# A change to a kernel

A Trainium2 kernel in Tile for eight cores. Each change is traced through the code before it is run; then its result is given, and at the end why.

## The inputs

From the reference program:

~~~python
D_MODEL = 1024
BATCH = 1
SEQ = 1024
DEPTH = 1
D_MIX = D_MODEL
D_A = D_MIX // 2
D_B = D_MIX - D_A
HEAD_DIM = 64
N_GROUPS_A = D_A // HEAD_DIM
N_GROUPS_B = D_B // HEAD_DIM
K_SHORT = 3
K_CONFORMER = 31
K_FFN = 3
D_FF = 2816
D_IN = 3 * D_A + 2 * D_B
RMS_EPS = 1e-6
LN_EPS = 1e-5
kernel_name = "hybrid_shortconv_conformer_convffn_block"
_drawn_inputs = setup_float32
def setup_float32(seed: int = 0) -> dict:
    key = jax.random.key(0)
    ks = jax.random.split(key, 16)
    f32 = jnp.float32
    def nrm(k, shape, scale):
        return jax.random.normal(k, shape, f32) * scale
    return {
        "x": jax.random.normal(ks[0], (BATCH, SEQ, D_MODEL), f32),
        "norm_mix_g": 1.0 + nrm(ks[1], (DEPTH, D_MODEL), 0.05),
        "w_in": nrm(ks[2], (DEPTH, D_MODEL, D_IN), D_MODEL ** -0.5),
        "conv_a_w": nrm(ks[3], (DEPTH, K_SHORT, D_A), K_SHORT ** -0.5),
        "conv_b_w": nrm(ks[4], (DEPTH, K_CONFORMER, D_B), K_CONFORMER ** -0.5),
        "conv_b_b": nrm(ks[5], (DEPTH, D_B), 0.02),
        "ln_b_g": 1.0 + nrm(ks[6], (DEPTH, D_B), 0.05),
        "ln_b_b": nrm(ks[7], (DEPTH, D_B), 0.02),
        "w_out": nrm(ks[8], (DEPTH, D_MIX, D_MODEL), D_MIX ** -0.5),
        "norm_ffn_g": 1.0 + nrm(ks[9], (DEPTH, D_MODEL), 0.05),
        "w_gate": nrm(ks[10], (DEPTH, D_MODEL, D_FF), D_MODEL ** -0.5),
        "w_up": nrm(ks[11], (DEPTH, D_MODEL, D_FF), D_MODEL ** -0.5),
        "conv_ffn_w": nrm(ks[12], (DEPTH, K_FFN, D_FF), K_FFN ** -0.5),
        "w_down": nrm(ks[13], (DEPTH, D_FF, D_MODEL), D_FF ** -0.5),
        "norm_final_g": 1.0 + nrm(ks[14], (D_MODEL,), 0.05),
    }
def setup_float32(seed=0):
    import zlib
    import numpy as np
    out = dict(_drawn_inputs(seed))
    spreads = {}
    factors = {'conv_b_b': 4.19, 'ln_b_b': 7.642}
    for name, (base, spread) in spreads.items():
        noise = np.random.default_rng([zlib.crc32(name.encode()), seed]).standard_normal(out[name].shape)
        drawn = base * np.exp(spread * noise) if base else spread * noise
        out[name] = __import__('jax').numpy.asarray(drawn.astype(out[name].dtype))
    for name, factor in factors.items():
        out[name] = (out[name] * factor).astype(out[name].dtype)
    return out
def setup_inputs():
    return {k: jnp.asarray(v).astype(jnp.bfloat16) for k, v in setup_float32(0).items()}
~~~

## The kernel

This version passes the check below. Lines that stand in the diff are not repeated here, as marked.

~~~python
import concourse.bass as bass
from concourse import mybir
from concourse.libnrt import (
    TRN2_NUM_CORES_PER_NODE as NODE,
    PhysicalAddress,
    get_dma_mask_from_physical,
    logical_to_physical_core_id,
)
from concourse.kernels.custom_comms.operand import DstId, remote_transfer
BF = mybir.dt.bfloat16
F32 = mybir.dt.float32
ACT = mybir.ActivationFunctionType
ALU = mybir.AluOpType
S, D, DFF = 1024, 1024, 2816
HALO = 16
NT = 288
XP = 96
# ... lines 18 to 23 stand in the diff
        "conv_b_w": (None, None, "hbm"),
        "conv_b_b": (None, "hbm"),
        "w_gate": (None, None, "hbm"),
        "w_up": (None, None, "hbm"),
        "conv_ffn_w": (None, None, "hbm"),
        "w_down": (None, "hbm", None),
    }
def _phys(arm, r):
    lg = arm.logical - arm.logical % 8 + r
    return logical_to_physical_core_id(lg, arm.node_id_4 & 1, trn_type="TRN2")
def _split_engines(src, dsts, per):
    taken, masks = 0, []
    for d in dsts:
        free = get_dma_mask_from_physical(src, d) & ~taken
        mine = [e for e in range(16) if free >> e & 1][:per]
        assert len(mine) == per
        m = sum(1 << e for e in mine)
        taken |= m
        masks.append(m)
    return masks
def kernel(tc, ins, outs):
# ... lines 45 to 50 stand in the diff
        tc.tile_pool(name="wts", bufs=1) as wts,
        tc.tile_pool(name="act", bufs=1) as act,
# ... lines 53 to 58 stand in the diff
        xt = [act.tile([XP, D], BF, name=f"xt{j}") for j in range(3)]
        xo = act.tile([65, 2, D], BF, name="xo")
        wi = {s: wts.tile([128, KD, 256], BF, name=f"wi{s}") for s in range(5)}
        wo = wts.tile([128, 8, D], BF, name="wo")
        FC = [(0, 4), (4, 8), (8, 11)]
# ... lines 64 to 88 stand in the diff
        V.memset(onb[:], 1.0)
        onl = cst.tile([128, 128], BF, name="onl")
# ... lines 91 to 245 stand in the diff
                A.activation(th[:], gt[:], ACT.Tanh, scale=0.5)
                pv_ = proj(SEG_V, i)
                vr = wrk2.tile([128, NT], BF, name="vr")
                V.scalar_tensor_tensor(vr[:], pv_[:], 0.5, R[:], ALU.mult, ALU.mult)
                u = act.tile([128, NT + 4], BF, name=f"u{i}")
# ... lines 251 to 266 stand in the diff
                        PE.matmul(pu[32 * s:32 * s + 32, :], idb[:, 32 * g:32 * g + 32], U[i][:, s:s + NW],
                                  start=True, stop=True, tile_position=(0, 32 * s), skip_group_check=True)
                    if g % 2 == 0:
# ... lines 270 to 335 stand in the diff
                return XM[dt // 3][:, dt % 3, :]
            for dt in range(8):
# ... lines 338 to 367 stand in the diff
                    (m,) = _split_engines(me, [pp], 16)
# ... lines 369 to 447 stand in the diff
~~~

## The check

Each version is built for the chip and then run in the instruction-level simulator with its race detector on. The run must end, and the outputs must be finite and agree with the reference within bounds. A version can fail by a data race, a semaphore race, a deadlock, NaN or inf, wrong values, a read of memory that it has not written, or a refusal by the build. The simulator fills memory that was never written with NaN and refuses most reads of bytes that still belong to an earlier tile. Tile gives a tile its slot at its first write; tiles of one tag take their slots in the order in which the code first writes them, while other ready work may be reordered; a deadlock over slots is found when the kernel is built.

## Change 1, to the kernel above

~~~diff
--- before.py
+++ after.py
@@ -18,6 +18,7 @@
 NB = 130
 NF = 11
 KD = D // 128
+DQ = D // 4
 def input_shard_spec():
     return {
         "conv_a_w": (None, None, "hbm"),
@@ -45,6 +46,7 @@
     nc = tc.nc
     out = outs[0]
     PE, V, A, G, SP = nc.tensor, nc.vector, nc.scalar, nc.gpsimd, nc.sync
+    ET = mybir.EngineType
     I = {k: v for k, v in ins.items()}
     with (
         tc.tile_pool(name="cst", bufs=1) as cst,
@@ -53,6 +55,7 @@
         tc.tile_pool(name="wrk", bufs=3) as wrk,
         tc.tile_pool(name="wrk2", bufs=2) as wrk2,
         tc.psum_pool(name="psb", bufs=8) as psb,
+        tc.manual_schedule(engines={ET.SP, ET.PE, ET.Pool}),
     ):
         def bank(shape, dt=F32):
             return psb.tile(shape, dt, name="bank", tag="bank")
@@ -64,25 +67,25 @@
         wg = [wts.tile([128, KD, (b - a) * 128], BF, name=f"wg{a}") for a, b in FC]
         wu = [wts.tile([128, KD, (b - a) * 128], BF, name=f"wu{a}") for a, b in FC]
         wd = [wts.tile([128, (b - a), D], BF, name=f"wd{a}") for a, b in FC]
-        NV = 65
-        vrow = cst.tile([NV, 128], BF, name="vrow")
+        NVA, NVB = 16, 49
+        vrA = cst.tile([NVA, 128], BF, name="vrA")
+        vrB = cst.tile([NVB, 128], BF, name="vrB")
         cw = cst.tile([32, 256], BF, name="cw")
-        gfin = cst.tile([128, D], BF, name="gfin")
+        gfin = cst.tile([128, DQ], BF, name="gfin")
         mask = cst.tile([128, NB], F32, name="mask")
         zero_d = nc.inline_tensor(__import__("numpy").zeros((128, 1), dtype="float32"), name="zcol")
         A.preload_act_table_set("silu_and_others")
+        wz = cst.tile([128, 512], BF, name="wz")
+        V.memset(wz[:], 0.0)
         V.memset(xt[0][0:HALO, :], 0.0)
         V.memset(xt[2][64:XP, :], 0.0)
-        V.memset(xo[0:1, 0, :], 0.0)
-        V.memset(xo[64:65, 1, :], 0.0)
-        V.memset(cw[:], 0.0)
-        V.memset(mask[:], 1.0)
         idf = cst.tile([128, 128], F32, name="idf")
         G.memset(idf[:], 1.0)
         G.affine_select(out=idf[:], in_=idf[:], pattern=[[-1, 128]], compare_op=ALU.is_equal,
                         fill=0.0, base=0, channel_multiplier=1)
         idb = cst.tile([128, 128], BF, name="idb")
         V.tensor_copy(idb[:], idf[:])
+        V.memset(cw[:], 0.0)
         onf = cst.tile([128, 128], F32, name="onf")
         V.memset(onf[:], 1.0)
         onb = cst.tile([128, 128], BF, name="onb")
@@ -91,155 +94,130 @@
         V.memset(onl[:], 1.0 / 512)
         nhalf = cst.tile([128, 4], F32, name="nhalf")
         V.memset(nhalf[:], -0.5)
+        epl = cst.tile([1, 65], F32, name="epl")
+        V.memset(epl[:], 512 * 1e-5)
+        V.memset(mask[:], 1.0)
         w_in = I["w_in"][0].rearrange("(k p) (s h c) -> s h p k c", p=128, s=5, h=2)
-        w_out = I["w_out"][0].rearrange("(ab h j p) d -> ab h p j d", ab=2, h=2, j=2, p=128)
+        w_out = I["w_out"][0].rearrange("(b j p) d -> b p j d", b=4, p=128)
         x = I["x"][0]
         SEG_H, SEG_BG, SEG_CG, SEG_V, SEG_G = range(5)
-        def rows(vec, n):
-            return vec.rearrange("(o n) -> o n", n=n)
-        off = {}
-        o = 0
-        def vload(name, src, n):
-            nonlocal o
-            A.dma_start(out=vrow[o:o + n, :], in_=src)
-            off[name] = o
-            o += n
-        vload("gm", rows(I["norm_mix_g"][0], 128), 8)
-        vload("gf", rows(I["norm_ffn_g"][0], 128), 8)
-        for t in range(3):
-            vload(f"ca{t}", rows(I["conv_a_w"][0][t], 128), 2)
-        vload("cbb", rows(I["conv_b_b"][0], 128), 2)
-        for t in range(3):
-            vload(f"cf{t}", rows(I["conv_ffn_w"][0][t], 128), NF)
+        for arm in tc.SwitchCoreId([ET.SP], n=NODE):
+            r = arm.logical % 8
+            base = 256 * (r // 2) - HALO
+            for j in (1, 0, 2):
+                lo, hi = base + XP * j, base + XP * (j + 1)
+                a, b = max(lo, 0), min(hi, S)
+                SP.dma_start(out=xt[j][a - lo:b - lo, :], in_=x[a:b, :])
+        def rows(vec):
+            return vec.rearrange("(o n) -> o n", n=128)
+        def rows2(mat):
+            return mat.rearrange("t (o n) -> (t o) n", n=128)
+        A.dma_start(out=vrA[0:8, :], in_=rows(I["norm_mix_g"][0]))
         A.dma_start(out=cw[0:31, :], in_=I["conv_b_w"][0])
-        off["lg"], off["lb"] = o, o + 4
-        with tc.manual_schedule(engines={mybir.EngineType.SP}):
-            for arm in tc.SwitchCoreId([mybir.EngineType.SP], n=NODE):
-                r = arm.logical % 8
-                q, h = r // 2, r % 2
-                base = 256 * q - HALO
-                for j in range(3):
-                    lo, hi = base + XP * j, base + XP * (j + 1)
-                    a, b = max(lo, 0), min(hi, S)
-                    SP.dma_start(out=xt[j][a - lo:b - lo, :], in_=x[a:b, :])
-                lg = I["ln_b_g"][0].rearrange("(h j p) -> h j p", h=2, p=128)
-                lb = I["ln_b_b"][0].rearrange("(h j p) -> h j p", h=2, p=128)
-                for hh in range(2):
-                    src = h if hh == 0 else 1 - h
-                    SP.dma_start(out=vrow[off["lg"] + 2 * hh:off["lg"] + 2 * hh + 2, :], in_=lg[src])
-                    SP.dma_start(out=vrow[off["lb"] + 2 * hh:off["lb"] + 2 * hh + 2, :], in_=lb[src])
-                for s in (SEG_G, SEG_V, SEG_CG, SEG_H, SEG_BG):
-                    SP.dma_start(out=wi[s][:], in_=w_in[s, h])
-                b0 = 256 * q + 128 * h - 1
-                for a in range(2):
-                    lo = b0 + 65 * a
-                    c, d = max(lo, 0), min(lo + 65, S)
-                    SP.dma_start(out=xo[c - lo:d - lo, a, :], in_=x[c:d, :])
-                if r == 0:
-                    SP.dma_start(out=mask[:, 0:1], in_=zero_d[:])
-                if r == 7:
-                    SP.dma_start(out=mask[:, NB - 1:NB], in_=zero_d[:])
-                for ab in range(2):
-                    for hh in range(2):
-                        src = h if hh == 0 else 1 - h
-                        SP.dma_start(out=wo[:, ab * 4 + hh * 2:ab * 4 + hh * 2 + 2, :], in_=w_out[ab, src])
-            wgs = I["w_gate"][0].rearrange("(k p) c -> p k c", p=128)
-            wus = I["w_up"][0].rearrange("(k p) c -> p k c", p=128)
-            wds = I["w_down"][0].rearrange("(f p) d -> p f d", p=128)
-            for c, (a, b) in enumerate(FC):
-                SP.dma_start(out=wg[c][:], in_=wgs[:, :, a * 128:b * 128])
-                SP.dma_start(out=wu[c][:], in_=wus[:, :, a * 128:b * 128])
-            for c, (a, b) in enumerate(FC):
-                SP.dma_start(out=wd[c][:], in_=wds[:, a:b, :])
-            SP.dma_start(out=gfin[:], in_=I["norm_final_g"][:].partition_broadcast(128))
+        A.dma_start(out=vrA[8:14, :], in_=rows2(I["conv_a_w"][0]))
+        A.dma_start(out=vrA[14:16, :], in_=rows(I["conv_b_b"][0]))
+        for arm in tc.SwitchCoreId([ET.SP], n=NODE):
+            r = arm.logical % 8
+            q, h = r // 2, r % 2
+            for s in (SEG_G, SEG_V, SEG_H, SEG_CG, SEG_BG):
+                SP.dma_start(out=wi[s][:], in_=w_in[s, h])
+            b0 = 256 * q + 128 * h - 1
+            for a in range(2):
+                lo = b0 + 65 * a
+                c, d = max(lo, 0), min(lo + 65, S)
+                SP.dma_start(out=xo[c - lo:d - lo, a, :], in_=x[c:d, :])
+            if r == 0:
+                SP.dma_start(out=mask[:, 0:1], in_=zero_d[:])
+            if r == 7:
+                SP.dma_start(out=mask[:, NB - 1:NB], in_=zero_d[:])
+        offB = {"gf": 0, "lg": 8, "lb": 12, "cf0": 16, "cf1": 16 + NF, "cf2": 16 + 2 * NF}
+        SP.dma_start(out=vrB[8:12, :], in_=rows(I["ln_b_g"][0]))
+        SP.dma_start(out=vrB[12:16, :], in_=rows(I["ln_b_b"][0]))
+        SP.dma_start(out=vrB[0:8, :], in_=rows(I["norm_ffn_g"][0]))
+        SP.dma_start(out=vrB[16:49, :], in_=rows2(I["conv_ffn_w"][0]))
+        for b in (2, 3, 0, 1):
+            SP.dma_start(out=wo[:, 2 * b:2 * b + 2, :], in_=w_out[b])
+        wgs = I["w_gate"][0].rearrange("(k p) c -> p k c", p=128)
+        wus = I["w_up"][0].rearrange("(k p) c -> p k c", p=128)
+        wds = I["w_down"][0].rearrange("(f p) d -> p f d", p=128)
+        for c, (a, b) in enumerate(FC):
+            SP.dma_start(out=wg[c][:], in_=wgs[:, :, a * 128:b * 128])
+            SP.dma_start(out=wu[c][:], in_=wus[:, :, a * 128:b * 128])
+        for c, (a, b) in enumerate(FC):
+            SP.dma_start(out=wd[c][:], in_=wds[:, a:b, :])
+        for s in range(4):
+            SP.dma_start(out=gfin[32 * s:32 * s + 32, :],
+                         in_=I["norm_final_g"][DQ * s:DQ * s + DQ].partition_broadcast(32))
         CV = act.tile([128, 4, NB], BF, name="CV")
         YA = act.tile([128, 4, NB], BF, name="YA")
         HP = act.tile([128, KD, NB], BF, name="HP")
-        DR = act.tile([128, D], BF, name="DR")
-        res = act.tile([128, 2, 8, 512], BF, name="res")
-        G.memset(res[:].rearrange("p a b c -> p (a b c)").bitcast(F32), 0.0)
+        DR = act.tile([128, 2, 512], BF, name="DR")
+        res = act.tile([128, 4, 8, DQ], BF, name="res")
         with tc.collective(replica_groups=[list(range(8))],
-                           shared_outs=[CV[:], YA[:], HP[:], DR[:], res[:]], sems=6) as cc:
-            s_cv, s_ya, s_h, s_d, s_f0, s_f1 = cc.sems
-            pv = bank([128, 128], BF)
-            PE.transpose(pv[:, :NV], vrow[:], idb[:NV, :NV])
-            vec = cst.tile([128, NV], F32, name="vec")
-            V.tensor_copy(vec[:], pv[:, :NV])
-            def col(name, i):
-                return vec[:, off[name] + i:off[name] + i + 1]
+                           shared_outs=[CV[:], YA[:], HP[:], DR[:], res[:]], sems=9) as cc:
+            s_cv, s_ya, s_h, s_d0, s_d1, *s_f = cc.sems
+            pz = bank([128, 512])
+            for _ in range(7):
+                PE.matmul(pz[:], wz[:, 0:128], wz[:], start=True, stop=True, skip_group_check=True)
+            pv = bank([128, NVA], BF)
+            PE.transpose(pv[:], vrA[:], idb[:NVA, :NVA])
+            vA = cst.tile([128, NVA], F32, name="vA")
+            V.tensor_copy(vA[:], pv[:])
             xT = act.tile([128, KD, NT], BF, name="xT")
             ssq = act.tile([XP, 3], F32, name="ssq")
-            for j in range(3):
+            junk = act.tile([128, D], BF, name="junk")
+            pw = None
+            for n, j in enumerate((1, 0, 2)):
                 pt = bank([128, KD, XP], BF)
                 for k in range(KD):
                     PE.transpose(pt[:, k, :], xt[j][:, k * 128:(k + 1) * 128], idb[:XP, :XP])
                 V.tensor_tensor(xT[:, :, XP * j:XP * (j + 1)], pt[:],
-                                vec[:, off["gm"]:off["gm"] + 8].unsqueeze(2).to_broadcast([128, KD, XP]),
-                                ALU.mult)
-                junk = act.tile([128, D], BF, name="junk", tag="junk")
+                                vA[:, 0:8].unsqueeze(2).to_broadcast([128, KD, XP]), ALU.mult)
                 A.activation(junk[:XP, :], xt[j][:], ACT.Square, accum_out=ssq[:, j:j + 1])
+                if n == 0:
+                    pw = bank([128, 8, 8])
+                    for g in range(8):
+                        for s in range(4):
+                            PE.matmul(pw[32 * s:32 * s + 32, g, :], cw[:, 32 * g:32 * g + 32],
+                                      idb[0:32, s:s + 29:4], start=True, stop=True,
+                                      tile_position=(0, 32 * s), skip_group_check=True)
             ms = act.tile([XP, 3], F32, name="ms")
             V.tensor_scalar(ms[:], ssq[:], 1.0 / D, 1e-6, ALU.mult, ALU.add)
             rs = act.tile([XP, 3], F32, name="rs")
             G.tensor_tensor(rs[:], ms[:], nhalf[:XP, :3], ALU.pow)
-            pr = bank([128, NT])
-            for j in range(3):
-                dg = wrk2.tile([XP, XP], F32, name="dg")
-                V.tensor_scalar_mul(dg[:], idf[:XP, :XP], rs[:, j:j + 1])
-                PE.matmul(pr[:, XP * j:XP * (j + 1)], onf[:XP, :], dg[:], start=True, stop=True)
-            R = act.tile([128, NT], F32, name="R")
-            V.tensor_copy(R[:], pr[:])
-            R2 = act.tile([128, NT], F32, name="R2")
-            G.tensor_tensor(R2[:], R[:], R[:], ALU.mult)
-            pw = bank([128, 8, 8])
-            for g in range(8):
-                for s in range(4):
-                    PE.matmul(pw[32 * s:32 * s + 32, g, :], cw[:, 32 * g:32 * g + 32],
-                              idb[0:32, s:s + 29:4], start=True, stop=True, tile_position=(0, 32 * s),
-                              skip_group_check=True)
             m32 = cst.tile([128, 32], F32, name="m32")
             V.tensor_reduce(m32[:], idf[:].rearrange("p (j c) -> p c j", c=32), mybir.AxisListType.X, ALU.add)
             wst = cst.tile([128, 64], F32, name="wst")
-            V.tensor_copy(wst[:], pw[:].rearrange("p g k -> p (g k)"))
+            A.copy(wst[:], pw[:].rearrange("p g k -> p (g k)"))
             W4 = cst.tile([128, 64, 32], BF, name="W4")
-            G.tensor_tensor(W4[:], wst[:].unsqueeze(2).to_broadcast([128, 64, 32]),
-                            m32[:].unsqueeze(1).to_broadcast([128, 64, 32]), ALU.mult)
-            def token_rstd(nm, parts, scale, eps):
-                n = len(parts)
-                pc = bank([65, n, 2])
-                for m, (src, ch) in enumerate(parts):
-                    for a in range(2):
-                        for j in range(ch):
-                            PE.matmul(pc[:, m, a:a + 1], src[:, j, 65 * a:65 * a + 65], onb[:, 0:1],
-                                      start=(j == 0), stop=(j == ch - 1), skip_group_check=True)
-                ve = act.tile([65, 2], F32, name=f"ve_{nm}")
-                if n == 1:
-                    V.tensor_scalar(ve[:], pc[:, 0, :], scale, eps, ALU.mult, ALU.add)
-                else:
-                    mc = act.tile([65, 2], F32, name=f"mc_{nm}")
-                    V.tensor_scalar_mul(mc[:], pc[:, 0, :], scale)
-                    m2 = act.tile([65, 2], F32, name=f"m2_{nm}")
-                    V.tensor_tensor(m2[:], mc[:], mc[:], ALU.mult)
-                    vv = act.tile([65, 2], F32, name=f"vv_{nm}")
-                    V.scalar_tensor_tensor(vv[:], pc[:, 1, :], scale, m2[:], ALU.mult, ALU.subtract)
-                    V.tensor_scalar(ve[:], vv[:], 0.0, eps, ALU.max, ALU.add)
-                rc = act.tile([65, 2], F32, name=f"rc_{nm}")
-                G.tensor_tensor(rc[:], ve[:], nhalf[:65, 0:2], ALU.pow)
-                pb = bank([128, NB])
-                for a in range(2):
-                    dg = act.tile([65, 65], F32, name=f"dg_{nm}{a}")
-                    V.tensor_scalar_mul(dg[:], idf[:65, :65], rc[:, a:a + 1])
-                    PE.matmul(pb[:, 65 * a:65 * a + 65], onf[:65, :], dg[:], start=True, stop=True)
-                return pb
-            def proj(seg, i, lo=0, hi=NT):
+            for i in range(2):
+                G.tensor_tensor(W4[:, 32 * i:32 * i + 32, :],
+                                wst[:, 32 * i:32 * i + 32].unsqueeze(2).to_broadcast([128, 32, 32]),
+                                m32[:].unsqueeze(1).to_broadcast([128, 32, 32]), ALU.mult)
+            def proj(seg, i, lo=0, hi=NT, mid=None):
                 p = bank([128, NT])
                 for k in range(KD):
                     PE.matmul(p[:, lo:hi], wi[seg][:, k, 128 * i:128 * (i + 1)], xT[:, k, lo:hi],
                               start=(k == 0), stop=(k == KD - 1))
+                    if mid and k == 3:
+                        mid()
                 return p
+            NW = 286
+            u4 = act.tile([128, 8, NW], BF, name="u4")
+            Yt = act.tile([128, 4, 258], BF, name="Yt")
+            R = act.tile([128, NT], F32, name="R")
+            R2 = act.tile([128, NT], F32, name="R2")
             U = []
-            for i in range(2):
+            def gated(i):
                 pg = proj(SEG_G, i)
+                if i == 0:
+                    pr = bank([128, NT])
+                    for j in range(3):
+                        dg = wrk2.tile([XP, XP], F32, name="dg")
+                        V.tensor_scalar_mul(dg[:], idf[:XP, :XP], rs[:, j:j + 1])
+                        PE.matmul(pr[:, XP * j:XP * (j + 1)], onf[:XP, :], dg[:], start=True, stop=True)
+                    V.tensor_copy(R[:], pr[:])
+                    G.tensor_tensor(R2[:], R[:], R[:], ALU.mult)
                 gt = wrk2.tile([128, NT], BF, name="gt")
                 V.tensor_tensor(gt[:], pg[:], R[:], ALU.mult)
                 th = wrk2.tile([128, NT], BF, name="th")
@@ -251,16 +229,7 @@
                 G.memset(u[:, NT:], 0.0)
                 V.scalar_tensor_tensor(u[:, :NT], th[:], 1.0, vr[:], ALU.add, ALU.mult)
                 U.append(u)
-            Yt = act.tile([128, 4, 258], BF, name="Yt")
-            CA = []
-            for i in range(2):
-                pc = proj(SEG_CG, i, 14, 274)
-                ca = wrk2.tile([128, 260], F32, name="ca")
-                V.tensor_tensor(ca[:], pc[:, 14:274], R2[:, 14:274], ALU.mult)
-                CA.append(ca)
-            NW = 286
-            u4 = act.tile([128, 8, NW], BF, name="u4")
-            for i in range(2):
+            def replicate(i):
                 for g in range(4):
                     pu = bank([128, NW])
                     for s in range(4):
@@ -270,66 +239,109 @@
                         A.copy(u4[:, 4 * i + g, :], pu[:])
                     else:
                         V.tensor_copy(u4[:, 4 * i + g, :], pu[:])
-            CC = []
-            for i in range(2):
-                ph = proj(SEG_H, i, 14, 274)
-                ch = wrk2.tile([128, 260], BF, name="ch")
-                V.tensor_tensor(ch[:], ph[:, 14:274], CA[i][:], ALU.mult)
-                CC.append(ch)
-            for i in range(2):
+            def conv_b(i):
                 pc = bank([128, 258])
                 for k in range(8):
                     for g in range(4):
                         PE.matmul(pc[32 * g:32 * g + 32, :], W4[:, (4 * i + g) * 8 + k, :],
                                   u4[:, 4 * i + g, 4 * k:4 * k + 258], start=(k == 0), stop=(k == 7),
                                   tile_position=(0, 32 * g), skip_group_check=True)
-                A.activation(Yt[:, 2 + i, :], pc[:], ACT.Identity, bias=col("cbb", i))
+                A.activation(Yt[:, 2 + i, :], pc[:], ACT.Identity, bias=vA[:, 14 + i:15 + i])
             def pair_send(idx, dst, sem):
-                for arm in tc.SwitchCoreId([mybir.EngineType.Pool], n=NODE):
+                for arm in tc.SwitchCoreId([ET.Pool], n=NODE):
                     r = arm.logical % 8
                     h = r % 2
                     me, pa = _phys(arm, r), _phys(arm, r ^ 1)
                     masks = _split_engines(me, [me, me, pa, pa], 4)
                     tr = []
                     for t, (m, d) in enumerate(zip(masks, (me, me, pa, pa))):
-                        own = t < 2
                         a = PhysicalAddress.from_phys(d)
-                        blk = h if own else 1 - h
+                        blk = h if t < 2 else 1 - h
                         j = t % 2
                         tr.append(remote_transfer(
                             dst_ids=[DstId(rid=a.rid, pnc=a.pnc)], dma_engine_mask=m, remote_sem=sem.sem,
                             src=Yt[:, idx + j, 128 * blk:128 * blk + NB],
-                            dst=dst[:, (0 if own else 2) + j, :]))
+                            dst=dst[:, 2 * h + j, :]))
                     cc.remote_dma_fused(tr)
                 cc.wait_inc(sem, 16, acquire=[dst[:]])
+            C4 = [None, None]
+            HH = [None, None]
+            def a_h(i):
+                ph = proj(SEG_H, i, 14, 274)
+                hh = wrk2.tile([128, 260], F32, name="hh")
+                V.tensor_tensor(hh[:], ph[:, 14:274], R2[:, 14:274], ALU.mult)
+                HH[i] = hh
+            def a_cg(i, mid=None):
+                pc = proj(SEG_CG, i, 14, 274, mid)
+                ch = wrk2.tile([128, 260], BF, name="ch")
+                V.tensor_tensor(ch[:], pc[:, 14:274], HH[i][:], ALU.mult)
+                c1 = wrk2.tile([128, 258], F32, name="c1", tag="cx")
+                A.activation(c1[:], ch[:, 0:258], ACT.Copy, scale=vA[:, 8 + i:9 + i])
+                c2 = wrk2.tile([128, 258], F32, name="c2", tag="cy")
+                V.scalar_tensor_tensor(c2[:], ch[:, 1:259], vA[:, 10 + i:11 + i], c1[:], ALU.mult, ALU.add)
+                c3 = wrk2.tile([128, 258], F32, name="c3", tag="cx")
+                V.scalar_tensor_tensor(c3[:], ch[:, 2:260], vA[:, 12 + i:13 + i], c2[:], ALU.mult, ALU.add)
+                c4 = wrk2.tile([128, 258], F32, name="c4")
+                G.tensor_tensor(c4[:], c3[:], R[:, 15:273], ALU.mult)
+                C4[i] = c4
+            def a_bg(i):
+                pb = proj(SEG_BG, i, 15, 273)
+                V.tensor_tensor(Yt[:, i, :], pb[:, 15:273], C4[i][:], ALU.mult)
+            def col_sums(pc, m, src, ch, extra=None):
+                for a in range(2):
+                    for j in range(ch):
+                        PE.matmul(pc[:, m, a:a + 1], src[:, j, 65 * a:65 * a + 65], onb[:, 0:1],
+                                  start=(j == 0), stop=(j == ch - 1 and not extra), skip_group_check=True)
+                    if extra:
+                        PE.matmul(pc[:, m, a:a + 1], extra[:], onf[0:1, 0:1], start=False, stop=True,
+                                  skip_group_check=True)
+            def to_all(rc, nm):
+                pb = bank([128, NB])
+                for a in range(2):
+                    dg = act.tile([65, 65], F32, name=f"dg_{nm}{a}")
+                    V.tensor_scalar_mul(dg[:], idf[:65, :65], rc[:, a:a + 1])
+                    PE.matmul(pb[:, 65 * a:65 * a + 65], onf[:65, :], dg[:], start=True, stop=True)
+                return pb
+            gated(0)
+            gated(1)
+            replicate(0)
+            a_h(0)
+            replicate(1)
+            conv_b(0)
+            conv_b(1)
             pair_send(2, CV, s_cv)
-            for i in range(2):
-                c1 = wrk2.tile([128, 258], F32, name="c1", tag="cx")
-                V.tensor_scalar_mul(c1[:], CC[i][:, 0:258], col("ca0", i))
-                c2 = wrk2.tile([128, 258], F32, name="c2", tag="cy")
-                V.scalar_tensor_tensor(c2[:], CC[i][:, 1:259], col("ca1", i), c1[:], ALU.mult, ALU.add)
-                c3 = wrk2.tile([128, 258], F32, name="c3", tag="cx")
-                V.scalar_tensor_tensor(c3[:], CC[i][:, 2:260], col("ca2", i), c2[:], ALU.mult, ALU.add)
-                c4 = wrk2.tile([128, 258], F32, name="c4", tag="cy")
-                G.tensor_tensor(c4[:], c3[:], R[:, 15:273], ALU.mult)
-                pb = proj(SEG_BG, i, 15, 273)
-                V.tensor_tensor(Yt[:, i, :], pb[:, 15:273], c4[:], ALU.mult)
-            pair_send(0, YA, s_ya)
+            a_cg(0)
+            a_h(1)
             sq = act.tile([128, 4, NB], BF, name="sq")
             A.activation(sq[:], CV[:], ACT.Square)
+            pcl = bank([65, 2, 2])
             pst = bank([128, NB])
-            for j in range(4):
-                PE.matmul(pst[:], onl[:], CV[:, j, :], start=(j == 0), stop=(j == 3))
-            lr = token_rstd("ln", [(CV, 4), (sq, 4)], 1.0 / 512, 1e-5)
-            mu = act.tile([128, NB], F32, name="mu")
-            V.tensor_copy(mu[:], pst[:])
+            rcl = act.tile([65, 2], F32, name="rcl")
             cen = act.tile([128, 4, NB], BF, name="cen")
-            V.tensor_tensor(cen[:], CV[:], mu[:].unsqueeze(1).to_broadcast([128, 4, NB]), ALU.subtract)
-            nrm = act.tile([128, 4, NB], BF, name="nrm")
-            V.tensor_tensor(nrm[:], cen[:], lr[:].unsqueeze(1).to_broadcast([128, 4, NB]), ALU.mult)
-            YB = act.tile([128, 4, NB], BF, name="YB")
-            for j in range(4):
-                A.activation(YB[:, j, :], nrm[:, j, :], ACT.Silu, bias=col("lb", j), scale=col("lg", j))
+            def ln_stats():
+                col_sums(pcl, 0, CV, 4)
+                col_sums(pcl, 1, sq, 4, epl)
+                for j in range(4):
+                    PE.matmul(pst[:], onl[:], CV[:, j, :], start=(j == 0), stop=(j == 3), skip_group_check=True)
+                m2 = act.tile([65, 2], F32, name="m2")
+                A.activation(m2[:], pcl[:, 0, :], ACT.Square, scale=1.0 / 512)
+                ve = act.tile([65, 2], F32, name="ve")
+                V.scalar_tensor_tensor(ve[:], pcl[:, 1, :], 1.0 / 512, m2[:], ALU.mult, ALU.subtract)
+                G.tensor_scalar(rcl[:], ve[:], 1e-5, -0.5, ALU.max, ALU.pow)
+                mu = act.tile([128, NB], F32, name="mu")
+                A.copy(mu[:], pst[:])
+                V.tensor_tensor(cen[:], CV[:], mu[:].unsqueeze(1).to_broadcast([128, 4, NB]), ALU.subtract)
+            a_cg(1, ln_stats)
+            a_bg(0)
+            a_bg(1)
+            pair_send(0, YA, s_ya)
+            pvb = bank([128, NVB], BF)
+            PE.transpose(pvb[:], vrB[:], idb[:NVB, :NVB])
+            vB = cst.tile([128, NVB], F32, name="vB")
+            V.tensor_copy(vB[:], pvb[:])
+            def colB(name, i):
+                return vB[:, offB[name] + i:offB[name] + i + 1]
+            lr = to_all(rcl, "ln")
             DT = [(0, 3), (3, 6), (6, 8)]
             XM = [bank([128, b - a, NB]) for a, b in DT]
             def xm(dt):
@@ -338,30 +350,80 @@
                 for a in range(2):
                     PE.matmul(xm(dt)[:, 65 * a:65 * a + 65], xo[:, a, dt * 128:(dt + 1) * 128], idb[:65, :65],
                               start=(dt % 3 == 0 and a == 0), stop=False, skip_group_check=True)
-            for c in range(8):
+            nrm = act.tile([128, 4, NB], BF, name="nrm")
+            YB = act.tile([128, 4, NB], BF, name="YB")
+            for j in range(0, 4, 2):
+                V.tensor_tensor(nrm[:, j:j + 2, :], cen[:, j:j + 2, :],
+                                lr[:].unsqueeze(1).to_broadcast([128, 2, NB]), ALU.mult)
+            for j in range(4):
+                A.activation(YB[:, j, :], nrm[:, j, :], ACT.Silu, bias=colB("lb", j), scale=colB("lg", j))
                 for dt in range(8):
-                    y = YA[:, c, :] if c < 4 else YB[:, c - 4, :]
-                    PE.matmul(xm(dt), wo[:, c, dt * 128:(dt + 1) * 128], y, start=False, stop=(c == 7),
+                    PE.matmul(xm(dt), wo[:, 4 + j, dt * 128:(dt + 1) * 128], YB[:, j, :], start=False, stop=False,
                               skip_group_check=True)
             hT = act.tile([128, KD, NB], BF, name="hT")
             hs = act.tile([128, KD, NB], BF, name="hs")
             xr = act.tile([128, KD, NB], BF, name="xr")
             for b, (a, e) in enumerate(DT):
+                for j in range(4):
+                    for dt in range(a, e):
+                        PE.matmul(xm(dt), wo[:, j, dt * 128:(dt + 1) * 128], YA[:, j, :], start=False,
+                                  stop=(j == 3), skip_group_check=True)
                 V.tensor_tensor(hT[:, a:e, :], XM[b][:],
-                                vec[:, off["gf"] + a:off["gf"] + e].unsqueeze(2).to_broadcast([128, e - a, NB]),
-                                ALU.mult)
+                                vB[:, a:e].unsqueeze(2).to_broadcast([128, e - a, NB]), ALU.mult)
                 A.activation(hs[:, a:e, :], XM[b][:], ACT.Square)
             for b, (a, e) in enumerate(DT):
                 A.copy(xr[:, a:e, :], XM[b][:])
-            rf = token_rstd("ffn", [(hs, KD)], 1.0 / D, 1e-6)
+            ST = [act.tile([128, NF, 128], BF, name=f"st{b}") for b in range(2)]
             RF = act.tile([128, NB], F32, name="RF")
+            def chunk(f):
+                c = 0 if f < 4 else 1 if f < 8 else 2
+                return c, (f - FC[c][0]) * 128
+            def unit_mm(blk, f):
+                H = hT if blk == 0 else HP
+                c, fo = chunk(f)
+                p = bank([128, NB + 128])
+                for k in range(KD):
+                    PE.matmul(p[:, :NB], wg[c][:, k, fo:fo + 128], H[:, k, :], start=(k == 0), stop=(k == KD - 1),
+                              skip_group_check=True)
+                for k in range(KD):
+                    PE.matmul(p[:, NB:], wu[c][:, k, fo:fo + 128], H[:, k, 1:129], start=(k == 0),
+                              stop=(k == KD - 1), skip_group_check=True)
+                return p
+            def unit_el(blk, f, p):
+                if blk == 0:
+                    gs = wrk.tile([128, NB], BF, name="gs")
+                    V.tensor_tensor(gs[:], p[:, :NB], RF[:], ALU.mult)
+                else:
+                    gs = p
+                t1 = wrk.tile([128, 128], F32, name="t1")
+                A.activation(t1[:], gs[:, 1:129], ACT.Copy, scale=colB("cf1", f))
+                t2 = wrk.tile([128, 128], F32, name="t2")
+                V.scalar_tensor_tensor(t2[:], gs[:, 0:128], colB("cf0", f), t1[:], ALU.mult, ALU.add)
+                t3 = wrk.tile([128, 128], F32, name="t3")
+                V.scalar_tensor_tensor(t3[:], gs[:, 2:130], colB("cf2", f), t2[:], ALU.mult, ALU.add)
+                si = wrk.tile([128, 128], BF, name="si")
+                A.activation(si[:], t3[:], ACT.Silu)
+                if blk == 0:
+                    sr = wrk.tile([128, 128], BF, name="sr")
+                    G.tensor_tensor(sr[:], si[:], RF[:, 1:129], ALU.mult)
+                    si = sr
+                V.tensor_tensor(ST[blk][:, f, :], p[:, NB:], si[:], ALU.mult)
+            pend = [unit_mm(0, 0), unit_mm(0, 1)]
+            pcf = bank([65, 1, 2])
+            col_sums(pcf, 0, hs, KD)
+            vf = act.tile([65, 2], F32, name="vf")
+            V.tensor_scalar(vf[:], pcf[:, 0, :], 1.0 / D, 1e-6, ALU.mult, ALU.add)
+            rcf = act.tile([65, 2], F32, name="rcf")
+            G.tensor_tensor(rcf[:], vf[:], nhalf[:65, 0:2], ALU.pow)
+            pend += [unit_mm(0, 2), unit_mm(0, 3)]
+            rf = to_all(rcf, "ffn")
             V.tensor_tensor(RF[:], rf[:], mask[:], ALU.mult)
             hN = act.tile([128, KD, NB], BF, name="hN")
             for k in range(0, KD, 4):
                 G.tensor_tensor(hN[:, k:k + 4, :], hT[:, k:k + 4, :],
                                 RF[:].unsqueeze(1).to_broadcast([128, 4, NB]), ALU.mult)
             def partner_send(dst, src, sem):
-                for arm in tc.SwitchCoreId([mybir.EngineType.Pool], n=NODE):
+                for arm in tc.SwitchCoreId([ET.Pool], n=NODE):
                     r = arm.logical % 8
                     me, pp = _phys(arm, r), _phys(arm, r ^ 1)
                     a = PhysicalAddress.from_phys(pp)
@@ -369,79 +431,81 @@
                     cc.remote_dma(dst, src, remote_sem=sem, pid=a.pnc, routing_id=a.rid, dma_engine_mask=m)
                 cc.wait_inc(sem, 16, acquire=[dst])
             partner_send(HP[:], hN[:], s_h)
-            ST = [act.tile([128, NF, 128], BF, name=f"st{b}") for b in range(2)]
-            for blk in range(2):
-                H = hT if blk == 0 else HP
+            for f in range(NF):
+                unit_el(0, f, pend[f])
+                if f + 4 < NF:
+                    pend.append(unit_mm(0, f + 4))
+            for f in range(NF):
+                unit_el(1, f, unit_mm(1, f))
+            dp = act.tile([128, 2, 512], BF, name="dp")
+            for half, sem in ((0, s_d0), (1, s_d1)):
+                p = bank([128, 512])
                 for f in range(NF):
-                    c = 0 if f < 4 else 1 if f < 8 else 2
-                    fo = (f - FC[c][0]) * 128
-                    pg = bank([128, NB])
-                    for k in range(KD):
-                        PE.matmul(pg[:], wg[c][:, k, fo:fo + 128], H[:, k, :], start=(k == 0), stop=(k == KD - 1))
-                    pu = bank([128, 128])
-                    for k in range(KD):
-                        PE.matmul(pu[:], wu[c][:, k, fo:fo + 128], H[:, k, 1:129], start=(k == 0), stop=(k == KD - 1))
-                    if blk == 0:
-                        gs = wrk.tile([128, NB], BF, name="gs")
-                        V.tensor_tensor(gs[:], pg[:], RF[:], ALU.mult)
-                    else:
-                        gs = pg
-                    t1 = wrk.tile([128, 128], F32, name="t1")
-                    A.activation(t1[:], gs[:, 1:129], ACT.Copy, scale=col("cf1", f))
-                    t2 = wrk.tile([128, 128], F32, name="t2")
-                    V.scalar_tensor_tensor(t2[:], gs[:, 0:128], col("cf0", f), t1[:], ALU.mult, ALU.add)
-                    t3 = wrk.tile([128, 128], F32, name="t3")
-                    V.scalar_tensor_tensor(t3[:], gs[:, 2:130], col("cf2", f), t2[:], ALU.mult, ALU.add)
-                    si = wrk.tile([128, 128], BF, name="si")
-                    A.activation(si[:], t3[:], ACT.Silu)
-                    if blk == 0:
-                        sr = wrk.tile([128, 128], BF, name="sr")
-                        G.tensor_tensor(sr[:], si[:], RF[:, 1:129], ALU.mult)
-                        si = sr
-                    V.tensor_tensor(ST[blk][:, f, :], pu[:], si[:], ALU.mult)
-            def down(ps, st, half, start, stop):
-                for f in range(NF):
-                    c = 0 if f < 4 else 1 if f < 8 else 2
-                    PE.matmul(ps[:], st[:, f, :], wd[c][:, f - FC[c][0], 512 * half:512 * half + 512],
-                              start=(start and f == 0), stop=(stop and f == NF - 1), skip_group_check=True)
-            dp = act.tile([128, D], BF, name="dp")
-            for half in range(2):
-                p = bank([128, 512])
-                down(p, ST[1], half, True, True)
-                A.copy(dp[:, 512 * half:512 * half + 512], p[:])
-            partner_send(DR[:], dp[:], s_d)
-            E = []
-            fs = act.tile([128, 2], F32, name="fs")
-            for half in range(2):
-                p = bank([128, 512])
-                for j in range(4):
-                    PE.matmul(p[:, 128 * j:128 * j + 128], xr[:, 4 * half + j, 1:129], idb[:],
-                              start=(j == 0), stop=False, skip_group_check=True)
-                down(p, ST[0], half, False, False)
-                PE.matmul(p[:], idb[:], DR[:, 512 * half:512 * half + 512], start=False, stop=True,
-                          skip_group_check=True)
-                jk = act.tile([128, D], BF, name="jk", tag="junk")
-                A.activation(jk[:, :512], p[:], ACT.Square, accum_out=fs[:, half:half + 1])
-                E.append(p)
-            fm = act.tile([128, 1], F32, name="fm")
-            V.tensor_tensor(fm[:], fs[:, 0:1], fs[:, 1:2], ALU.add)
-            fe = act.tile([128, 1], F32, name="fe")
-            V.tensor_scalar(fe[:], fm[:], 1.0 / D, 1e-6, ALU.mult, ALU.add)
-            fr = act.tile([128, 1], F32, name="fr")
-            G.tensor_tensor(fr[:], fe[:], nhalf[:, 0:1], ALU.pow)
-            fin = act.tile([128, 2, 512], BF, name="fin")
-            for half, sem in ((0, s_f0), (1, s_f1)):
-                V.scalar_tensor_tensor(fin[:, half, :], E[half][:], fr[:], gfin[:, 512 * half:512 * half + 512],
-                                       ALU.mult, ALU.mult)
-                for arm in tc.SwitchCoreId([mybir.EngineType.Pool], n=NODE):
+                    c, fo = chunk(f)
+                    PE.matmul(p[:], ST[1][:, f, :], wd[c][:, fo // 128, 512 * half:512 * half + 512],
+                              start=(f == 0), stop=(f == NF - 1), skip_group_check=True)
+                A.copy(dp[:, half, 0:256], p[:, 0:256])
+                V.tensor_copy(dp[:, half, 256:512], p[:, 256:512])
+                partner_send(DR[:, half, :], dp[:, half, :], sem)
+            Qm = cst.tile([128, 4, 32], F32, name="Qm")
+            V.tensor_copy(Qm[:], m32[:].unsqueeze(1).to_broadcast([128, 4, 32]))
+            fin = act.tile([128, 4, DQ], BF, name="fin")
+            fs = act.tile([128, 4], F32, name="fs")
+            E = [bank([128, DQ]) for _ in range(4)]
+            drf = DR[:].rearrange("p a b -> p (a b)")
+            def own(p, fa, fb):
+                t0 = 32 * p
+                if fa == 0:
+                    for j in range(2):
+                        for s in range(4):
+                            PE.matmul(E[p][32 * s:32 * s + 32, 128 * j:128 * j + 128],
+                                      xr[:, 2 * s + j, 1 + t0:33 + t0], idb[:], start=(j == 0), stop=False,
+                                      tile_position=(0, 32 * s), skip_group_check=True)
+                for f in range(fa, fb):
+                    c, fo = chunk(f)
+                    for s in range(4):
+                        PE.matmul(E[p][32 * s:32 * s + 32, :], ST[0][:, f, t0:t0 + 32],
+                                  wd[c][:, fo // 128, DQ * s:DQ * s + DQ], start=False, stop=False,
+                                  tile_position=(0, 32 * s), skip_group_check=True)
+            def received(p):
+                for s in range(4):
+                    PE.matmul(E[p][32 * s:32 * s + 32, :], idb[:, 32 * p:32 * p + 32], drf[:, DQ * s:DQ * s + DQ],
+                              start=False, stop=True, tile_position=(0, 32 * s), skip_group_check=True)
+                jk = wrk2.tile([128, DQ], BF, name="jk")
+                A.activation(jk[:], E[p][:], ACT.Square, accum_out=fs[:, p:p + 1])
+            def finish(p):
+                pq = bank([128, 1])
+                PE.matmul(pq[:], Qm[:].rearrange("p a b -> p (a b)"), fs[:, p:p + 1], start=True, stop=True)
+                fe = wrk2.tile([128, 1], F32, name="fe")
+                V.tensor_scalar(fe[:], pq[:], 1.0 / D, 1e-6, ALU.mult, ALU.add)
+                fr = wrk2.tile([128, 1], F32, name="fr")
+                G.tensor_tensor(fr[:], fe[:], nhalf[:, 0:1], ALU.pow)
+                V.scalar_tensor_tensor(fin[:, p, :], E[p][:], fr[:], gfin[:], ALU.mult, ALU.mult)
+                for arm in tc.SwitchCoreId([ET.Pool], n=NODE):
                     r = arm.logical % 8
                     me, zz = _phys(arm, r), _phys(arm, 0)
                     a = PhysicalAddress.from_phys(zz)
                     m = get_dma_mask_from_physical(me, zz)
-                    cc.remote_dma(res[:, half, r, :], fin[:, half, :], remote_sem=sem, pid=a.pnc,
+                    cc.remote_dma(res[:, p, r, :], fin[:, p, :], remote_sem=s_f[p], pid=a.pnc,
                                   routing_id=a.rid, dma_engine_mask=m)
                     if r == 0:
                         n = sum(bin(get_dma_mask_from_physical(_phys(arm, i), zz)).count("1") for i in range(8))
-                        cc.wait_inc(sem, n, acquire=[res[:, half]])
-                ov = out[0].rearrange("(r p) (v d) -> p v r d", p=128, v=2)
-                (SP if half == 0 else A).dma_start(out=ov[:, half], in_=res[:, half])
+                        cc.wait_inc(s_f[p], n, acquire=[res[:, p]])
+                ov = out[0].rearrange("(r v t) (s c) -> v s t r c", v=4, t=32, c=DQ)
+                for arm in tc.SwitchCoreId([ET.SP], n=NODE):
+                    if arm.logical % 8 == 0:
+                        for s in range(4):
+                            SP.dma_start(out=ov[p, s], in_=res[32 * s:32 * s + 32, p])
+            own(0, 0, NF)
+            own(1, 0, 4)
+            received(0)
+            own(1, 4, NF)
+            received(1)
+            finish(0)
+            own(2, 0, NF)
+            received(2)
+            finish(1)
+            own(3, 0, NF)
+            received(3)
+            finish(2)
+            finish(3)
~~~

### Trace

1. Hunks in order.
 - `DQ = D // 4`; `ET`; one outer `manual_schedule` over SP, PE and Pool.
 - `vrow` splits into `vrA` (16 rows) and `vrB` (49). `gfin` becomes [128,256]. `wz` is new. The memsets of `cw` and `mask` move. Both memsets of `xo` go.
 - `epl` is new. The loads are reordered, and `w_out` and the ln vectors are loaded in one global order.
 - `DR` and `res` are reshaped. The `res` memset goes. Semaphores go from 6 to 9.
 - Warm-up matmuls `pz`, transposes into `vA`, `pw` moved, `proj` gains `mid`.
 - `gated`, `replicate`, `conv_b`, `a_h`, `a_cg`, `a_bg`, `col_sums`, `to_all` and `ln_stats`; `pair_send` places blocks by `2 * h + j`.
 - The out-projection is split into a YB part and a YA part. FFN units share one bank. The down projection goes to four `E` banks, with four sends and quartered output DMAs.

2. Small vectors. `vrA` rows 0:8, 8:14 and 14:16 are all loaded. `rows2(conv_a_w)` gives row 8+2t+i, and the readers use `8 + i`, `10 + i`, `12 + i`, then `14 + i` for the bias. `vrB` is filled by 0:8, 8:12, 12:16 and 16:49, and `offB` agrees (16, 27, 38). No row of either tile is unwritten.

3. Does `xt` keep its edges? Core 0 has `base` = -16. For j=0, lo=-16 and a=0, so rows 16:96 are loaded, and `V.memset(xt[0][0:HALO, :], 0.0)` remains. Core 7 has base 752. For j=2, lo=944 and b=1024, so rows 0:80 are loaded; rows 80:96 are covered by the kept memset of 64:96. Closed.

4. Does `xo` keep its edges? The removed lines are `V.memset(xo[0:1, 0, :], 0.0)` and `V.memset(xo[64:65, 1, :], 0.0)`. What writes `xo` now is `SP.dma_start(out=xo[c - lo:d - lo, a, :], in_=x[c:d, :])`.
 - Core 0: q=0, h=0, `b0` = -1. For a=0, lo=-1, c=0, d=64, so rows 1:65 are written and row 0 is not. For a=1, lo=64, d=129, so all 65 rows are written.
 - Core 3 (q=1, h=1): b0 = 383, and both loads cover 65 rows.
 - Core 7: b0 = 895. For a=0, 895:960 is complete. For a=1, lo=960, d=min(1025,1024)=1024, so rows 0:64 are written and row 64 is not.
 No added line writes either row, and every gap in the shown kernel that could hold one is filled by the diff. `xo` is one tile of the bufs=1 pool `act`, so no earlier generation under this tag supplies the bytes.

5. Is that row consumed, or masked away? The reader is `PE.matmul(xm(dt)[:, 65 * a:65 * a + 65], xo[:, a, ...], idb[:65, :65], ...)`. As the Trainium skill's TensorE page gives it, a matmul is lhsT.T @ rhs, so the sum runs over all 65 partitions of `xo`. On core 0, column n gets xo[0,m]·idb[0,n] plus the rest. For n≠0 that term is NaN·0 = NaN. By this arithmetic all 65 columns of the a=0 half would be NaN, not only the halo column.
 `mask` cannot rescue it: `V.tensor_tensor(RF[:], rf[:], mask[:], ALU.mult)` would multiply NaN by 0 or 1. `hT`, `hs` and `xr` would copy the NaN on, `xr` goes straight into `E`, and core 0's first tokens go on to `res` and the output. Core 7 would do the same for its last half. This is independent of schedule.

6. Does an earlier stop intervene? Pair exchange: each core sends two pieces to itself and two to its partner on four engines each, so each receiver counts 4·4 = 16, matching `cc.wait_inc(sem, 16, ...)`. Own and partner writes go to blocks 2h+j with different h, hence are disjoint. `cc.sems` unpacks 5+4 = 9, as declared, and each `s_f[p]` serves one send. Closed.

7. PSUM slots, eight of them. At the out-projection three `XM` banks are live. Two FFN units and `pcf` make six, two more units eight, and `rf` needs a ninth. `pcf` frees after `vf`, and the `XM` banks after `hT`, `hs` and `xr`, none of which needs later PE work. In the loop, `unit_el(0, f, ...)` precedes `unit_mm(0, f + 4)`. At the end the four `E` banks plus `pq` make five. No slot cycle appears. `pcl` and `pst` are first written inside `mid`, after their neighbour `p`, in code order.

8. PE order across pauses. `a_cg(1, ln_stats)` leaves p's group open at k=3 while `pcl` and `pst` write other banks, so no `first_mm` clears it. In `unit_mm` the second group's start clears the bank's bits after the first group has ended; the PSUM page says data stay. In `own`, each start is in its own quadrant, and the j=1 columns find clear bits and overwrite. Closed.

9. Operand legality of additions. `G.tensor_scalar(rcl...)` and c4's multiply read SBUF only. The `ve` operation has one PSUM input. `epl` at one partition by 65 against `onf[0:1, 0:1]` adds 512·1e-5 per token, which becomes 1e-5 after the 1/512. The warm-up reads `wz`, which is memset, and nobody reads `pz`.

10. Removed `res` memset. `res[32 * s:32 * s + 32, p]` is read only in the arm `arm.logical % 8 == 0`, after core 0 waits for the pieces from all eight cores, and those cover all r and all 256 columns. So this removal is harmless, unlike that of `xo`. `Qm` sums partitions equal modulo 32, which are the four column quarters of one token.

11. How does step 4 show itself? Row 0 on core 0 was written by nothing, and it is not bytes of an earlier tile of this tag. Never-written memory is filled with NaN, and the matmul reads it. The other arms write the row, so at tile level `xo` counts as written. The fault is an unwritten read by cause, but the likely first sight of it is NaN. Forecast: the run fails with NaN from the out-projection on cores 0 and 7, because the two `xo` edge memsets are gone. A report of an uninitialised read is the less likely form.

Verdict before the run: it produces NaN or inf (chance of passing: 4 in 100).

### Result

The version was refused by the build.

~~~text
AssertionError: tensor_scalar on nc.gpsimd: op0=max and op1=pow must each be one of bypass, add, subtract, mult, max, min, is_equal, is_gt, is_ge, is_le, is_lt, the Pool engine's TENSOR_SCALAR op set (neuron-cc: NCC_IXCG966 "Instruction engine check failed (Pool)"; a bit-vector op pair is a Vector-engine-only form there, NCC_IBIR766). not_equal and the bit-vector ops run on nc.vector.tensor_scalar; divide, pow, mod and abs_max on neither engine's tensor_scalar
~~~

## Trying a fix

The build stopped at `G.tensor_scalar(rcl[:], ve[:], 1e-5, -0.5, ALU.max, ALU.pow)` in `ln_stats`, which change 1 added. The message names op0=max and op1=pow: the Pool op set has max but not pow, and neither engine's `tensor_scalar` takes pow, so moving the line to VectorE would not help. Step 9 checked only its memory. A repair must supply max(ve, 1e-5) to the power -0.5. VectorE can do the clamp, and the kernel's own form, `G.tensor_tensor` with `nhalf` and pow, can do the power; no other printed `tensor_scalar` uses pow. Behind this stands the fault of steps 4 and 5: with both `xo` memsets removed, row 0 of half 0 on core 0 and row 64 of half 1 on core 7 have no writer. Both memsets must come back before the loads.

~~~diff
--- before.py
+++ after.py
@@ -80,4 +80,6 @@
         V.memset(xt[0][0:HALO, :], 0.0)
         V.memset(xt[2][64:XP, :], 0.0)
+        V.memset(xo[0:1, 0, :], 0.0)
+        V.memset(xo[64:65, 1, :], 0.0)
         idf = cst.tile([128, 128], F32, name="idf")
         G.memset(idf[:], 1.0)
@@ -328,5 +330,7 @@
                 ve = act.tile([65, 2], F32, name="ve")
                 V.scalar_tensor_tensor(ve[:], pcl[:, 1, :], 1.0 / 512, m2[:], ALU.mult, ALU.subtract)
-                G.tensor_scalar(rcl[:], ve[:], 1e-5, -0.5, ALU.max, ALU.pow)
+                vx = act.tile([65, 2], F32, name="vx")
+                V.tensor_scalar(vx[:], ve[:], 1e-5, 0.0, ALU.max, ALU.add)
+                G.tensor_tensor(rcl[:], vx[:], nhalf[:65, 0:2], ALU.pow)
                 mu = act.tile([128, NB], F32, name="mu")
                 A.copy(mu[:], pst[:])
~~~

The clamp pairs max with add on VectorE, as the old `token_rstd` did, and the pow has the form that already builds for `rs`. The epsilon is still added once, through `epl`; `vx` costs eight bytes per partition. The `xo` edge rows are zero before the loads, so no NaN enters `XM`. What remains is what the early refusal may have hidden: a further refusal, the one-partition fp32 matmul in `pcl`, or the ordering of the new sends. A pass is somewhat more likely than not. Chance of passing: 66 in 100.

The patched version passed the check.

The run confirms that the patched version builds and agrees with the reference; it was not run on a chip. The patch cures the fault and gives up only the fused clamp-and-power and the removal of two memsets. The `xo` hunk was never run alone, so its need rests on the code. "Both memsets must come back" is too strong: any writer of those zeros would do. "Eight bytes" is `vx`'s data; its slot is padded to 32.

## Why change 1 failed

The deciding rule comes from the message: the builder holds the ops of a `tensor_scalar` to a set for that instruction and engine, apart from where the operands live. Before the change, `token_rstd` kept the clamp in a VectorE `tensor_scalar` and gave the power its exponent as a tensor operand.

A second fault played no part in the refusal and rests on the check's own rule against a read of memory that the kernel has not written. The two removed memsets had supplied the edge rows that the clipped loads leave out.

On a chip. The build refuses this version, so no program exists and nothing reaches a chip.

The trace in hindsight. Step 9 went wrong. It set out to test operand legality and passed `G.tensor_scalar(rcl...)` because it "read SBUF only". That is true and does not settle whether the ops are accepted. The diff's additions put the power for `rcf` and `fr` through `G.tensor_tensor` with `nhalf`, as the kept line for `rs` does; the new line was the one place where `pow` stood in a `tensor_scalar`. That contrast, in print, called for a check of the op set.

Step 6 asked whether an earlier stop intervened but looked only at the pair exchange and the semaphore counts, not at what the build accepts. Step 11 then ranked a run-time fault first, so its forecast and the verdict, both of NaN, are false: the build stopped before any run.

The unwritten `xo` rows of steps 4 and 5 follow from the printed code, and the patched version writes both. NaN from them was never seen in a run, since no version was run with the power mended and the rows left unwritten.

To carry over. When a change fuses two elementwise instructions into one `tensor_scalar`, check each ALU op against that instruction's op set on that engine, as well as where the operands live. A `pow` accepted by GpSimd `tensor_tensor` is not thereby accepted by `tensor_scalar`.
